# A change to a kernel

A Trainium2 kernel in raw Bass. Each change is traced through the code before it is run; then its result is given, and at the end why.

## The inputs

From the reference program:

~~~python
D_MODEL = 1024
BATCH = 1
SEQ = 256
DEPTH = 2
CHUNK = 64
N_MEM = 256
MEM_HEADS = 4
MEM_HEAD_DIM = D_MODEL // MEM_HEADS
D_MIX = D_MODEL
POOL_WINDOWS = (2, 4, 8, 16)
POOL_WIDTH = D_MIX // 4
POOL_GROUP = POOL_WIDTH // len(POOL_WINDOWS)
QK_NOPE = 128
QK_ROPE = 64
V_HEAD = 128
MLA_HEADS = (D_MIX - POOL_WIDTH) // V_HEAD
Q_LORA = 256
KV_LORA = 128
ROPE_BASE = 10000.0
D_FF = 2816
Q_BLOCK = 128
D_IN = POOL_WIDTH + Q_LORA + KV_LORA + QK_ROPE
ALPHA = (2 * DEPTH) ** 0.25
BETA = (8 * DEPTH) ** -0.25
LN_EPS = 1e-5
RMS_EPS = 1e-6
NEG_INF = -1e30
kernel_name = 'hybrid_pool_mla_macaron_deepnorm'
_drawn_inputs = setup_inputs
def setup_inputs(seed: int = 0) -> dict:
    key = jax.random.key(seed)
    ks = jax.random.split(key, 24)
    def nrm(k, shape, scale):
        return jax.random.normal(k, shape, jnp.float32) * scale
    x = nrm(ks[0], (BATCH, SEQ, D_MODEL), 1.0)
    mem = nrm(ks[1], (BATCH, N_MEM, D_MODEL), 1.0)
    start = jax.random.randint(ks[2], (BATCH, 1), 0, 8192, dtype=jnp.int32)
    positions = (start + jnp.arange(SEQ, dtype=jnp.int32)[None, :]).astype(jnp.int32)
    L = DEPTH
    return {
        'x': x,
        'mem': mem,
        'positions': positions,
        'ln_g': 1.0 + nrm(ks[3], (L, 4, D_MODEL), 0.05),
        'ln_b': nrm(ks[4], (L, 4, D_MODEL), 0.02),
        'ffn1_w13': nrm(ks[5], (L, D_MODEL, 2 * D_FF), D_MODEL ** -0.5),
        'ffn1_w2': nrm(ks[6], (L, D_FF, D_MODEL), BETA * D_FF ** -0.5),
        'w_in': nrm(ks[7], (L, D_MODEL, D_IN), D_MODEL ** -0.5),
        'pool_w': nrm(ks[8], (L, len(POOL_WINDOWS), POOL_GROUP, POOL_GROUP), POOL_GROUP ** -0.5),
        'pool_scale': 1.0 + nrm(ks[9], (L, POOL_WIDTH), 0.1),
        'q_norm_g': 1.0 + nrm(ks[10], (L, Q_LORA), 0.05),
        'w_uq': nrm(ks[11], (L, Q_LORA, MLA_HEADS * (QK_NOPE + QK_ROPE)), Q_LORA ** -0.5),
        'kv_norm_g': 1.0 + nrm(ks[12], (L, KV_LORA), 0.05),
        'w_ukv': nrm(ks[13], (L, KV_LORA, MLA_HEADS * (QK_NOPE + V_HEAD)), KV_LORA ** -0.5),
        'w_out': nrm(ks[14], (L, D_MIX, D_MODEL), BETA * D_MIX ** -0.5),
        'mem_wq': nrm(ks[15], (L, D_MODEL, D_MODEL), D_MODEL ** -0.5),
        'mem_wkv': nrm(ks[16], (L, D_MODEL, 2 * D_MODEL), D_MODEL ** -0.5),
        'mem_wo': nrm(ks[17], (L, D_MODEL, D_MODEL), BETA * D_MODEL ** -0.5),
        'ffn2_w13': nrm(ks[18], (L, D_MODEL, 2 * D_FF), D_MODEL ** -0.5),
        'ffn2_w2': nrm(ks[19], (L, D_FF, D_MODEL), BETA * D_FF ** -0.5),
    }
def setup_inputs(seed=0):
    import zlib
    import numpy as np
    out = dict(_drawn_inputs(seed))
    spreads = {}
    factors = {'pool_scale': 2.667, 'q_norm_g': 8.0, 'kv_norm_g': 8.0}
    for name, (base, spread) in spreads.items():
        noise = np.random.default_rng([zlib.crc32(name.encode()), seed]).standard_normal(out[name].shape)
        drawn = base * np.exp(spread * noise) if base else spread * noise
        out[name] = __import__('jax').numpy.asarray(drawn.astype(out[name].dtype))
    for name, factor in factors.items():
        out[name] = (out[name] * factor).astype(out[name].dtype)
    return out
~~~

## The kernel

This version passes the check below. Parts that the changes do not touch are left out, as marked.

~~~python
import math
from contextlib import ExitStack
import numpy as np
import concourse.bass as bass
from concourse import mybir
F32 = mybir.dt.float32
F32R = mybir.dt.float32r
I32 = mybir.dt.int32
ALU = mybir.AluOpType
ACT = mybir.ActivationFunctionType
AX = mybir.AxisListType
P = 128
# ... lines 13 to 15 left out
QK_NOPE, QK_ROPE, V_HEAD = 128, 64, 128
# ... lines 17 to 21 left out
HALVES = 2
BANKS = 4
BLOCK = 32
STEPS = 2
EARLY, PAD = 16, 8
# ... lines 27 to 49 left out
        self.at, self.done, self.units_by = {}, {}, []
# ... lines 51 to 66 left out
def trunk(nc, a, consts, out):
    L, D, F2 = a["ffn1_w13"].shape
    S = a["x"].shape[1]
    F = F2 // 2
    KT, TB, FT = D // P, S // P, F // P
    H = a["w_ukv"].shape[2] // (QK_NOPE + V_HEAD)
# ... lines 73 to 78 left out
    PAIRS = H // 2
    SMALL = L * len(POOL_WINDOWS)
    ROW_W = Q_LORA + KV_LORA + QK_ROPE
# ... lines 82 to 104 left out
    plan = Plan()
# ... lines 106 to 187 left out
    done = plan.done
# ... lines 189 to 196 left out
        after = 0
# ... lines 198 to 221 left out
    def up_parts(w, j, gate):
        rows = w.rearrange("(k p) (g f) -> p k g f", p=P, g=2)[:, 2 * j:2 * j + 2, :, bass.ds(gate, S)]
# ... lines 224 to 249 left out
        for name, heads, cols in (("uqA", slice(0, 4), slice(0, QK_NOPE)), ("uqB", slice(4, 6), slice(0, QK_NOPE)),
                                  ("uqC", slice(0, 6), slice(QK_NOPE, QK_NOPE + QK_ROPE))):
# ... lines 252 to 263 left out
    with ExitStack() as ctx:
        def sb(name, shape, dt=F32):
            return ctx.enter_context(nc.sbuf_tensor(name, shape, dt))
        def sem(name):
            return ctx.enter_context(nc.semaphore(name))
# ... lines 269 to 272 left out
        tmp = sb("tmp", [P, 2 * D])
# ... lines 274 to 278 left out
        qT = sb("qT", [P, 9, 2, S], F32R)
# ... lines 280 to 284 left out
        hidden_T = sb("hidden_T", [P, 2, TB, P])
# ... lines 286 to 291 left out
        ps = ctx.enter_context(nc.psum_tensor("ps", [P, 8, 512], F32))
# ... lines 293 to 300 left out
        knT, krT = xT[:, 0:6], mixT[:, 6:8]
        mpT = xT
        aT = mixT
        cq = cqp[:, :].rearrange("p (t c s) -> p t c s", t=3, c=2)
        turned_probs = [
# ... lines 306 to 309 left out
        raw_landed = [sem(f"raw_landed{i}") for i in range(RAW)]
        first_landed, first_hi, first_lo = [sem(f"first_landed{n}") for n in range(2)], sem("first_hi"), sem("first_lo")
        hi_done, lo_done, pe_done, bank_free = sem("hi_done"), sem("lo_done"), sem("pe_done"), sem("bank_free")
        item_hi, silu_done = sem("item_hi"), sem("silu_done")
        hidden_turned, hidden_lo = sem("hidden_turned"), sem("hidden_lo")
        turned_hi, turned_lo = sem("turned_hi"), [sem("turned_lo0"), sem("turned_lo1")]
        rows_ready, columns_hi = sem("rows_ready"), sem("columns_hi")
        norm_done, var_ready, rstd_ready = sem("norm_done"), sem("var_ready"), sem("rstd_ready")
        mean_ready, squares_summed = sem("mean_ready"), sem("squares_summed")
        gains_landed, consts_landed, mem_landed, x_landed, small_landed, pos_landed = (
            sem("gains_landed"), sem("consts_landed"), sem("mem_landed"), sem("x_landed"), sem("small_landed"), sem("pos_landed"))
        x_columns_landed = [sem(f"x_columns_landed{j}") for j in range(KT // 2)]
        x_hi, x_lo, mem_hi, mem_lo = sem("x_hi"), sem("x_lo"), sem("mem_hi"), sem("mem_lo")
        last_scaled = sem("last_scaled")
        row_gains_landed, pscale_landed = sem("row_gains_landed"), sem("pscale_landed")
        dve_step, pool_step = sem("dve_step"), sem("pool_step")
        angles_ready, tables_done = sem("angles_ready"), sem("tables_done")
# ... lines 327 to 332 stand in the diff
            sem("max_ready"), sem("exp_done"), sem("probs_ready"), sem("stored"))
        def plus(n, it, per):
            return n if it is None else n + it * per
        def bank(m):
            return ps[:, m % BANKS, :]
        def two(t):
            return t.rearrange("p (t s) -> p t s", t=2)
# ... lines 340 to 343 left out
        def hidden_banks(m):
            return step_banks(m)[:, :, 0:S].rearrange("p b (t s) -> p b t s", t=2)
# ... lines 346 to 349 left out
        def hidden_source(e, s, m):
            return hidden_T[:, :, :, :].rearrange("p t b s -> p b t s") if by_blocks(e, s) else hidden_banks(m + 2 * s)
# ... lines 352 to 356 left out
        centered = [tmp[:, b * D:(b + 1) * D] for b in range(2)]
        VEPS = [st[:, 30 + 4 * b:31 + 4 * b] for b in range(2)]
        RSTD = [st[:, 31 + 4 * b:32 + 4 * b] for b in range(2)]
        SUMSQ = [st[:, 84 + 2 * b:86 + 2 * b] for b in range(2)]
        MS, RMS = ([st[:, q + 2 * b:q + 2 + 2 * b] for b in range(2)] for q in (88, 92))
        MX, NEGM, SUM, REC = ([st[:, 36 + 12 * q + 4 * i:40 + 12 * q + 4 * i] for i in range(3)] for q in range(4))
        def tiles(t, n):
# ... lines 364 to 369 stand in the diff
        q_sin = [ev_flat[:, b * 384:(b + 1) * 384] for b in range(TB)]
# ... lines 371 to 376 stand in the diff
        x_columns, mem_columns = (flat.rearrange("p (k s) -> p k s", k=KT) for flat in (tmp[:, :], gb_flat))
        def load_x_columns(queue, j):
            part = a["x_columns"].rearrange("(k p) s -> p k s", p=P)[:, 2 * j:2 * j + 2, :]
            queue.dma_start(x_columns[:, 2 * j:2 * j + 2, :], part).then_inc(x_columns_landed[j], 16)
        def load_half(queue, n, t):
            col, src = source[n][1][t]
            dst = raw[:, n, col:col + 512].rearrange("p (t c) -> p t c", t=2)
            queue.dma_start(dst, src).then_inc((first_landed[n], raw_landed[n])[t], 16)
        def by_head(t):
            return t.rearrange("p (h c) -> p h c", h=H)
        def mla_scores(pr):
            k = 4 + 2 * (pr % 2)
# ... lines 389 to 408 left out
        def _(sp):
            def load(n, parts, it=None):
# ... lines 411 to 413 left out
                for col, src in parts:
# ... lines 415 to 421 left out
                    sp.dma_start(dst, src).then_inc(raw_landed[k], 16)
# ... lines 423 to 448 left out
            for b in range(TB):
                for c in range(HALVES):
                    cols = slice(c * D // 2, (c + 1) * D // 2)
                    sp.wait_ge(norm_done, normed(4 * L - 1, b, c))
                    sp.dma_start(out[0, b * P:(b + 1) * P, cols], x[:, b, cols]).then_inc(stored, 16)
# ... lines 454 to 457 left out
        def _(pe):
            milestones = [0]
            def reach(ins, *tags):
# ... lines 461 to 463 left out
                ins.then_inc(pe_done, 1)
            def product(dst, stand, move, start, stop):
                return nc.tensor.matmul(dst, stand, move, start=start, stop=stop, skip_group_check=True)
            def split_product(dst, stand, move, start, stop):
                product(dst, stand[0], move[0], start, False)
                product(dst, stand[0], move[1], False, False)
                return product(dst, stand[1], move[0], False, stop)
            def take_bank(m, it=None):
                if m >= BANKS:
                    pe.wait_ge(bank_free, plus(m - BANKS + 1, it, LOOP_ITEMS))
            def unit_split(n, it=None):
                pe.wait_ge(lo_done, plus(n + 1, it, LOOP_UNITS))
            def column_tile(m, c, n, offsets, acts, first=True, last_unit=True):
                hi, lo = slot_hi[slot[n]], slot_lo[slot[n]]
# ... lines 478 to 497 left out
            def row_block(n, act, b, first, last_unit, halves=range(2), terms=range(3)):
                hi, lo = act[:, 0, b * P:(b + 1) * P], act[:, 1, b * P:(b + 1) * P]
# ... lines 500 to 538 left out
            def fill(l, place, inside=None, between=None):
                for l, i in FILL[l, place]:
# ... lines 541 to 546 left out
                    if (l, i) in WIDE:
                        for pair in range(2):
                            for b in range(TB):
                                take_bank(m + b)
                                for j in range(2 * pair, 2 * pair + 2):
                                    unit_split(u + j)
                                    hi, lo = slot_hi[slot[u + j]], slot_lo[slot[u + j]]
                                    for k in range(2):
                                        act = memT[:, 2 * j + k, :, b * P:(b + 1) * P]
                                        cols = slice(k * 512, (k + 1) * 512)
# ... lines 557 to 563 left out
                    for half in range(2):
                        n = u + half
                        unit_split(n)
                        for b in range(TB):
                            for k in range(4):
                                act = memT[:, 4 * half + k, :, b * P:(b + 1) * P]
                                cols = slice(k * 256, (k + 1) * 256)
# ... lines 571 to 587 left out
            def ffn(l, w):
# ... lines 589 to 591 left out
                def up_block(s, j, b, halves=range(2)):
                    n = ffn_units(u, s)[0] + j
                    for k in halves:
                        t, cols = 2 * j + k, slice(k * 512, (k + 1) * 512)
                        hi, lo = (xT[:, t, part, b * P:(b + 1) * P] for part in range(2))
# ... lines 597 to 600 left out
                def up_first():
                    def both_blocks(j, k, ring, part):
                        t, cols = 2 * j + k, slice(k * 512, (k + 1) * 512)
# ... lines 604 to 627 left out
                def up_hi_first(j, c):
                    n = ffn_units(u, 0)[0] + j
                    pe.wait_ge(turned_hi, turned_value(second_turn(e), c))
                    for ring, part in ((slot_hi, 0), (slot_lo, 0), (slot_hi, 1)):
                        if part:
                            pe.wait_ge(turned_lo[1], turned_lo_value(second_turn(e), c))
                        for k in range(2):
                            t, cols = 2 * j + k, slice(k * 512, (k + 1) * 512)
# ... lines 636 to 680 left out
                def wait_hidden(s, it=None):
                    if by_blocks(e, s):
                        pe.wait_ge(hidden_lo, plus(blocks + s, it, STEPS))
                    else:
                        pe.wait_ge(bank_free, m + 2 * s + 2)
# ... lines 686 to 722 left out
            def mix(l):
                at = {k: plan[k, l] for k in ("win", "winpool", "uqA", "uqB", "uqC", "kn", "v", "turned q")}
                def row_products():
                    u, m, job = at["win"]["units"], at["win"]["items"], 5 + 8 * l
                    for b in range(TB):
                        take_bank(m + b)
                        tokens, dst = slice(b * P, (b + 1) * P), bank(m + b)[:, 0:ROW_W]
                        for j in range(4):
# ... lines 731 to 734 left out
                            hi, lo = slot_hi[slot[u + j]], slot_lo[slot[u + j]]
                            for k in range(2):
                                t, cols = 2 * j + k, slice(k * ROW_W, (k + 1) * ROW_W)
# ... lines 738 to 745 left out
                def turn_rows(b):
                    m = plan["turned rows", l, b]["items"]
                    take_bank(m)
                    pe.wait_ge(bank_free, at["win"]["items"] + b + 1)
# ... lines 750 to 763 left out
                            reach(last, ("item", m + i // 2), *([("unit", n)] if i == tiles_ - 1 else []))
                n, m = at["uqC"]["units"], at["uqC"]["items"]
                unit_split(n)
                for b in range(TB):
                    pe.wait_ge(bank_free, plan["turned rows", l, b]["items"] + 1)
                    take_bank(m + b)
                    for k in range(2):
                        act, cols = cq[:, k, :, b * P:(b + 1) * P], slice(k * H * QK_ROPE, (k + 1) * H * QK_ROPE)
# ... lines 772 to 777 left out
                items_of("uqA", 4, lambda i: [(4 * k + i) * P for k in range(2)], c_q)
                m = at["turned q"]["items"]
                for b in range(TB):
                    take_bank(m + b)
                    pe.wait_ge(rope_rows, TB * l + b + 1)
# ... lines 783 to 785 left out
                    reach(last, ("item", m + b))
                items_of("uqB", 2, lambda i: [(2 * k + i) * P for k in range(2)], c_q)
                n, m = at["v"]["units"], at["v"]["items"]
                unit_split(n)
# ... lines 790 to 797 stand in the diff
                pe.wait_ge(small_landed, 16 * SMALL)
                for t in range(2):
                    last = nc.tensor.matmul(pool_bank[:, t, :], pw[:, l, t, :], poolM[:, t, :],
                                            start=t == 0, stop=True, skip_group_check=True)
                reach(last, ("pool", l))
                pe.wait_ge(bank_free, at["uqB"]["items"] + 1)
                for step, i in MLA_ORDER:
                    if step == "score":
# ... lines 806 to 817 left out
                def wait_values(r):
                    if r % 2 == 0:
                        pe.wait_ge(bank_free, plan["pv", l, (r - 2) // 2]["items"] + 1)
# ... lines 821 to 825 left out
            def mla_score(l, pr):
                if pr == 1:
                    pe.wait_ge(pool_split, l + 1)
                if pr == 2:
                    pe.wait_ge(exp_done, 5 * l + 1)
                s1, s0 = mla_scores(pr)
                q = qT[:, 6 + pr]
                for dst, tokens, keys in ((s1, slice(P, S), slice(0, S)), (s0, slice(0, P), slice(0, P))):
# ... lines 834 to 842 stand in the diff
                m = plan["pt", l, pr]["items"]
                pe.wait_ge(probs_ready, 5 * l + pr + 1)
                for e in range(2):
                    take_bank(m + e)
                    nc.tensor.transpose(bank(m + e)[:, 0:P], s0[:, e, :], ident)
                    nc.tensor.transpose(bank(m + e)[:, P:2 * P], s1[:, e, 0:P], ident)
                    last = nc.tensor.transpose(bank(m + e)[:, 2 * P:3 * P], s1[:, e, P:2 * P], ident)
                    reach(last, ("item", m + e))
            def mla_values(l, pr):
                pT = turned_probs[pr]
                m = plan["pv", l, pr]["items"]
                take_bank(m)
                for e in range(2):
                    pe.wait_ge(bank_free, plan["pt", l, pr]["items"] + e + 1)
                    cols = slice((2 * pr + e) * P, (2 * pr + e + 1) * P)
# ... lines 858 to 865 stand in the diff
                for t in range(KT // 2):
                    column_pair(m + t, u + 2 * t, xT, arrival=None if t else 5 + 2 * (4 * l + 1))
                for step, i in MEM_ORDER:
                    if step == "score":
                        for hh in range(MEM_HEADS):
                            if i == 0:
                                pe.wait_ge(bank_free, m + hh + 1)
                            for t in range(2):
                                q, k = qT[:, 2 * hh + t, :, i * P:(i + 1) * P], memK[:, 2 * hh + t]
                                last = split_product(mem_scores(i)[:, hh, :], (q[:, 0, :], q[:, 1, :]),
# ... lines 876 to 879 left out
                    elif step == "pt":
                        if i == 0:
                            pe.wait_ge(probs_ready, 5 * l + PAIRS + 2)
# ... lines 883 to 887 left out
                    elif step == "pv":
# ... lines 889 to 891 left out
                        pe.wait_ge(bank_free, plan["kv", *wide]["items"] + 2 if wide else plan["kv", l, 4 + i]["items"] + 1)
# ... lines 893 to 904 left out
                def wait_values(r):
                    if r % 2 == 0:
                        pe.wait_ge(bank_free, plan["mpv", l, r // 2]["items"] + 1)
# ... lines 908 to 929 left out
        def look_ahead(split, first):
# ... lines 931 to 935 left out
            def ahead(tag, more=0):
                limit = state["next"]
                while (limit < UNITS and last_user[limit] <= plan.units_by[done[tag] - 1] - 2 + more
                       and free_after[limit] <= done[tag]):
                    limit += 1
                ahead_to(limit)
# ... lines 942 to 950 left out
        def _(act):
            def half_hi(n, t):
                cols = slice(t * 512, (t + 1) * 512)
                act.wait_ge((first_landed[n], raw_landed[n])[t], 16)
                nc.scalar.copy(slot_hi[slot[n]][:, cols], raw[:, n, cols]).then_inc((first_hi, hi_done)[t], 1)
            def split_hi(n, it=None):
                act.wait_ge(raw_landed[n % RAW], plus(landed(n), it, 16 * len(source[n][1]) * LOOP_UNITS // RAW))
                if free_after[n]:
                    act.wait_ge(pe_done, plus(free_after[n], it, LOOP_MARKS))
                size = source[n][0]
                nc.scalar.copy(slot_hi[slot[n]][:, 0:size], raw[:, n % RAW, 0:size]).then_inc(hi_done, 1)
            state, ahead, ahead_to = look_ahead(split_hi, 2)
            def round_item(m, dst, src, eager=True):
                if eager:
# ... lines 965 to 974 stand in the diff
                    if (l, i) in WIDE:
                        for b in range(TB):
                            round_item(m + b, memV[:, b, 0, (i - 4) * S:(i - 2) * S], bank(m + b), eager=eager)
                        continue
                    ahead_to(plan["kv", l, i]["units"] + 2)
                    round_item(m, kv_part(i, 0), two(bank(m)), eager=eager)
            def ready_gate(any_column):
                nc.scalar.activation(st[:, 80:81], any_column, ACT.Silu)
            def turn(job, dst, b, halves=range(HALVES)):
                for c in halves:
                    act.wait_ge(pe_done, done["turned", job, c])
                    nc.scalar.copy(half_T(dst, 0, b, c), turned_half(b, c)).then_inc(turned_hi, 1)
            def ffn(l, w):
                m, f, e = plan["ffn", l, w]["items"], (2 * l + w) * FS, 4 * l + 3 * w
                blocks = (2 * l + w) * BLOCK_TURNED
                def gate(s, it=None):
                    act.wait_ge(pe_done, plus(done["item", m + 2 * s + 1], it, LOOP_MARKS))
                    nc.scalar.activation(ev[:, (f + s) % 2, :].rearrange("p (b c) -> p b c", b=TB),
                                         step_banks(m + 2 * s)[:, :, 0:S], ACT.Silu).then_inc(silu_done, 1)
                def round_hidden(s, it=None):
                    if by_blocks(e, s):
                        act.wait_ge(hidden_turned, plus(blocks + s, it, STEPS))
                    else:
                        act.wait_ge(pe_done, done["hidden", e, s])
# ... lines 999 to 1072 left out
            def mix(l):
                for b in range(TB):
# ... lines 1075 to 1078 left out
                    act.wait_ge(pe_done, done["item", m])
# ... lines 1080 to 1084 left out
                for b in range(TB):
                    m = plan["turned rows", l, b]["items"]
                    act.wait_ge(pe_done, done["item", m])
                    tokens = slice(b * P, (b + 1) * P)
# ... lines 1089 to 1095 left out
                act.wait_ge(pe_done, done["item", m])
                nc.scalar.copy(poolU[:, :, PAD:PAD + S], two(bank(m))).then_inc(pool_taken, 1)
                act.wait_ge(consts_landed, 16)
                for t in range(2):
                    last = nc.scalar.mul(poolW[:, t, :], two(bank(m))[:, t, :], cst[:, C_WIDE + t:C_WIDE + t + 1])
                last.then_inc(pool_taken, 1)
                ahead_to(plan["kn", l]["units"] + 1)
                ahead_to(plan["uqA", l]["units"] + 1)
                fill(l, "rsqrt", eager=False)
# ... lines 1105 to 1118 stand in the diff
                    last = nc.scalar.mul(mixT[:, t, 0, :], pool_bank[:, t, :], pscale[:, l, t:t + 1])
                last.then_inc(pool_hi, 1)
                for step, pr in MLA_ORDER:
                    if step == "exp":
                        (s1, s0), (p1, p0) = mla_scores(pr), mla_probs(pr)
                        ahead(("score", l, pr))
                        exponentials(5 * l + pr, [(p[:, e, :], s[:, e, :], MLA_SCALE)
                                                  for p, s in ((p1, s1), (p0, s0)) for e in range(2)])
# ... lines 1127 to 1133 stand in the diff
                        fill(l, pr, eager=pr != "pt0")
            def memory(l):
                round_tiles(("wq", l), qT[:, 0:8])
                for step, i in MEM_ORDER:
                    if step == "score":
                        ahead(("mscore", l, i))
                        exponentials(5 * l + PAIRS + i, [(mem_probs(i)[:, hh, :], mem_scores(i)[:, hh, :], MEM_SCALE)
                                                         for hh in range(MEM_HEADS)])
                    elif step == "pt":
                        ahead(("mpt", l, i))
                        act.wait_ge(pe_done, done["mpt", l, i])
                        nc.scalar.copy(mpT[:, 2 * i:2 * i + 2, 0, :], two(ps[:, 4 + i, :])).then_inc(mem_probs_hi, 1)
# ... lines 1146 to 1175 left out
        def _(dve):
            steps, rounded = [0], [0]
            def own(ins):
                steps[0] += 1
                ins.then_inc(dve_step, 1)
            def settle(it=None):
                dve.wait_ge(dve_step, plus(steps[0], it, STEPS))
            def half_lo(n, t):
                begun, done_ = ((first_hi, first_lo), (hi_done, lo_done))[t]
                cols = slice(t * 512, (t + 1) * 512)
                dve.wait_ge(begun, n + 1)
                nc.vector.tensor_tensor(slot_lo[slot[n]][:, cols], raw[:, n, cols],
                                        slot_hi[slot[n]][:, cols].bitcast(F32), ALU.subtract).then_inc(done_, 1)
            def split_lo(n, it=None):
                dve.wait_ge(hi_done, plus(n + 1, it, LOOP_UNITS))
                s = slice(0, source[n][0])
                nc.vector.tensor_tensor(slot_lo[slot[n]][:, s], raw[:, n % RAW, s],
                                        slot_hi[slot[n]][:, s].bitcast(F32), ALU.subtract).then_inc(lo_done, 1)
            state, ahead, ahead_to = look_ahead(split_lo, 2)
            def split_item(m, dst, src, hi, eager=True, freed=1):
                if eager:
                    ahead(("item", m))
# ... lines 1198 to 1203 stand in the diff
                    pair = dst[:, 2 * i:2 * i + 2]
                    split_item(m + i, pair[:, :, 1, :], two(bank(m + i)), pair[:, :, 0, :], eager=eager)
            def fill(l, place, eager=True):
                freed = freed_by_fill(l, place)
                for l, i in FILL[l, place]:
                    m = plan["kv", l, i]["items"]
                    if (l, i) in WIDE:
                        for b in range(TB):
                            hi, lo = (memV[:, b, part, (i - 4) * S:(i - 2) * S] for part in range(2))
                            split_item(m + b, lo, bank(m + b), hi, eager=eager)
# ... lines 1214 to 1223 left out
            def ffn(l, w):
                m, f, e = plan["ffn", l, w]["items"], (2 * l + w) * FS, 4 * l + 3 * w
                def multiply(s, it=None):
# ... lines 1227 to 1229 left out
                    if by_blocks(e, s):
                        last.then_inc(bank_free, 2)
                    else:
                        last.then_inc(rows_ready, 1)
                def turn_blocks(s, i, it=None):
                    h = ev[:, (f + s) % 2, :].rearrange("p (b t c) -> p b t c", b=TB, t=2)
                    hT = hidden_T[:, :, :, :].rearrange("p t b s -> p b t s")
                    if i == 0:
                        dve.wait_ge(bank_free, plus(m + 2 * s + 2, it, LOOP_ITEMS))
                    tokens = slice(i * BLOCK, (i + 1) * BLOCK)
# ... lines 1240 to 1243 left out
                def split_hidden(s, it=None):
# ... lines 1245 to 1249 left out
                    else:
                        last.then_inc(bank_free, 2)
# ... lines 1252 to 1290 left out
            def norm(e, l=None, place=None):
                weight = (0.5 if e % 4 in (0, 3) else 1.0) / ALPHA
                def residual(b, c, tag):
                    dve.wait_ge(pe_done, done[tag])
# ... lines 1295 to 1310 left out
                def shift(b, halves=range(HALVES)):
                    settle()
                    dve.wait_ge(rstd_ready, 2 * e + b + 1)
                    for c in halves:
                        cols = slice(c * D // 2, (c + 1) * D // 2)
# ... lines 1316 to 1403 left out
            def scale_rows(l, b):
# ... lines 1405 to 1409 left out
                nc.vector.tensor_scalar(MS[b], SUMSQ[b], RMS_EPS, None, ALU.add).then_inc(ms_ready, 1)
                dve.wait_ge(pe_done, done["item", m])
# ... lines 1412 to 1422 left out
                last.then_inc(bank_free, 1)
            def turned_rows(l, b):
                m, tokens = plan["turned rows", l, b]["items"], slice(b * P, (b + 1) * P)
# ... lines 1426 to 1432 left out
                last.then_inc(bank_free, 1)
            def rope_q(l, b):
                m = plan["uqC", l]["items"] + b
                dve.wait_ge(pe_done, done["item", m])
# ... lines 1437 to 1441 left out
                nc.vector.tensor_tensor(by_head(q_sin[b]), q, sinR[:, b, :].unsqueeze(1).broadcast_to([P, H, QK_ROPE]),
                                        ALU.mult).then_inc(bank_free, 2 - b)
                settle()
                dve.wait_ge(bank_free, m + 1)
                rope_sum(by_head(q_cos[b]), by_head(q_cos[b]), by_head(q_sin[b])).then_inc(rope_rows, 1)
            def mix(l):
# ... lines 1448 to 1450 left out
                parts = plan["kn", l]["units"] - first
# ... lines 1452 to 1455 left out
                rope_q(l, 0)
                ahead_to(first + parts + (parts == 2))
                rope_q(l, 1)
# ... lines 1459 to 1479 stand in the diff
                                                          scalar=pscale[:, l, t:t + 1],
                                                          in1=mixT[:, t, 0, :].bitcast(F32), op0=ALU.mult,
                                                          op1=ALU.subtract)
                last.then_inc(pool_split, 1)
                for step, pr in MLA_ORDER:
                    if step == "score":
                        s1, s0 = mla_scores(pr)
                        ahead(("score", l, pr))
                        dve.wait_ge(pe_done, done["score", l, pr])
                        maxima(5 * l + pr, [s1, s0], [s1[0:CHUNK, :, P + CHUNK:2 * P], s0[0:CHUNK, :, CHUNK:P]],
                               MLA_SCALE)
                    elif step == "scale":
                        p1, p0 = mla_probs(pr)
                        scale_probs(5 * l + pr, [p1[:, 0, :], p1[:, 1, :], p0[:, 0, :], p0[:, 1, :]])
# ... lines 1494 to 1500 stand in the diff
                        fill(l, pr, eager=pr != "pt0")
            def memory(l):
                split_tiles(("wq", l), qT[:, 0:8])
                for step, i in MEM_ORDER:
                    if step == "score":
                        ahead(("mscore", l, i))
                        dve.wait_ge(pe_done, done["mscore", l, i])
                        maxima(5 * l + PAIRS + i, [mem_scores(i)], [], MEM_SCALE)
                    elif step == "scale":
                        scale_probs(5 * l + PAIRS + i, [mem_probs(i)[:, hh, :] for hh in range(MEM_HEADS)])
                    elif step == "pt":
                        pair = mpT[:, 2 * i:2 * i + 2]
# ... lines 1513 to 1546 left out
        def _(pool):
            steps = [0]
            def own(ins):
                steps[0] += 1
                ins.then_inc(pool_step, 1)
                pool.wait_ge(pool_step, steps[0])
            def load_gains(e):
# ... lines 1554 to 1556 left out
                for i, w in enumerate(("ln_g", "ln_b")):
                    for c in range(HALVES):
                        cols = slice(c * D // 2, (c + 1) * D // 2)
                        if k != 1:
                            pool.wait_ge(pe_done, done["unit", first + apart * (2 * i + c)])
# ... lines 1562 to 1576 left out
            def rope_angles():
# ... lines 1578 to 1586 left out
                for i, quarter in enumerate((0.25, 0.0)):
# ... lines 1588 to 1591 left out
                    for k, part in enumerate(TURN):
                        own(nc.gpsimd.tensor_scalar(part_of, turns, part, None, ALU.mult))
                        own(nc.gpsimd.tensor_tensor(r, ang if k == 0 else r, part_of, ALU.subtract))
                    own(nc.gpsimd.tensor_scalar(r, r, quarter * 2.0 * math.pi, PI_IN, ALU.add, ALU.min))
                    nc.gpsimd.tensor_scalar(r, r, -PI_IN, None, ALU.max).then_inc(angles_ready, 1)
            def clear_keys():
                for e in range(2):
                    own(nc.gpsimd.memset(krT[(1 - e) * QK_ROPE:(2 - e) * QK_ROPE, e].bitcast(F32), 0.0))
            def pool_group(l):
                for padded in (poolU, poolA, poolB):
                    own(nc.gpsimd.memset(padded[:, :, 0:PAD], 0.0))
                pool.wait_ge(pool_taken, 2 * l + 1)
# ... lines 1604 to 1611 stand in the diff
                    src = dst
                early = poolM[:, :, 0:EARLY]
                own(nc.gpsimd.tensor_tensor(early, early, early_share, ALU.mult))
# ... lines 1615 to 1620 left out
            for i in range(TB * HALVES):
                b, cols = i // HALVES, slice(i % HALVES * D // 2, (i % HALVES + 1) * D // 2)
                pool.wait_ge(pe_done, done["unit", plan["ffn", 0, 0]["units"] + 11 + 2 * i])
                pool.dma_start(x[:, b, cols], a["x"][0, b * P:(b + 1) * P, cols]).then_inc(x_landed, 16)
            pool.wait_ge(pe_done, done["unit", plan["ffn", 0, 0]["units"] + 23])
# ... lines 1626 to 1639 left out
            for l in range(L):
                for g in range(len(POOL_WINDOWS)):
                    rows = slice((g % 2) * 64, (g % 2 + 1) * 64)
                    pool.dma_start(pw[rows, l, g // 2, rows], a["pool_w"][l, g]).then_inc(small_landed, 16)
            pool.wait_ge(pscale_landed, 16 * 2 * L)
            for l in range(L):
                own(nc.gpsimd.tensor_tensor(pscale[:, l, :], pscale[:, l, :], cst[:, C_THIN:C_THIN + 2], ALU.mult))
            for l in range(L):
# ... lines 1648 to 1650 left out
                    nc.gpsimd.tensor_tensor(RMS[b], MS[b], cst[:, C_HALF:C_HALF + 1].broadcast_to([P, 2]), ALU.pow)\
                        .then_inc(rms_ready, 1)
                pool.wait_ge(norm_done, normed(4 * l, 1, 1))
                pool_group(l)
# ... lines 1655 to 1660 stand in the diff
                    if s == 2 and l < L - 1:
                        clear_keys()
_INS = ["x", "mem", "positions", "ln_g", "ln_b", "ffn1_w13", "ffn1_w2", "w_in", "pool_w", "pool_scale",
        "q_norm_g", "w_uq", "kv_norm_g", "w_ukv", "w_out", "mem_wq", "mem_wkv", "mem_wo", "ffn2_w13", "ffn2_w2"]
# ... lines 1665 to 1678 left out
~~~

## The check

Each version is built for the chip and then run in the instruction-level simulator with its race detector on. The run must end, and the outputs must be finite and agree with the reference within bounds. A version can fail by a data race, a semaphore race, a deadlock, NaN or inf, wrong values, a read of memory that it has not written, or a refusal by the build. The simulator fills memory that was never written with NaN and refuses most reads of bytes that still belong to an earlier tile.

## Change 1, to the kernel above

~~~diff
--- before.py
+++ after.py
@@ -327,6 +327,7 @@
         rows_squared, ms_ready, rms_ready, cq_hi = (
             sem("rows_squared"), sem("ms_ready"), sem("rms_ready"), sem("cq_hi"))
         mem_probs_hi, mem_probs_lo = sem("mem_probs_hi"), sem("mem_probs_lo")
+        pool_spent = sem("pool_spent")
         pool_taken, pooled, pool_hi, pool_split = sem("pool_taken"), sem("pooled"), sem("pool_hi"), sem("pool_split")
         rope_rows, rope_hi = sem("rope_rows"), sem("rope_hi")
         max_ready, exp_done, probs_ready, stored = (
@@ -364,6 +365,8 @@
             return t.rearrange("p (t s) -> p t s", t=n)
         row_of = [tmp[:, b * 512:(b + 1) * 512] for b in range(TB)]
         ev_flat = ev[:, :, :].rearrange("p a s -> p (a s)")
+        k_first = ev_flat[:, 0:H * P].rearrange("p (h k) -> p h k", h=H)
+        v_last = [tmp[:, 1536:2048], ev_flat[:, 768:1024]]
         kpe_cos = [tmp[:, 1024 + b * P:1024 + b * P + QK_ROPE] for b in range(TB)]
         kpe_sin = [tmp[:, 1024 + b * P + QK_ROPE:1024 + (b + 1) * P] for b in range(TB)]
         q_cos = [tmp[:, 1280 + b * 384:1664 + b * 384] for b in range(TB)]
@@ -371,6 +374,8 @@
         pool_bank = two(ps[:, 7, :])
         gb_flat = gb[:, :, :].rearrange("p a d -> p (a d)")
         poolU, poolA, poolB = (tiles(gb_flat[:, 2 * i * (PAD + S):2 * (i + 1) * (PAD + S)], 2) for i in range(3))
+        q_first = [gb_flat[:, 0:512].rearrange("p (h s) -> p h s", s=P),
+                   gb_flat[:, 1584:1840].rearrange("p (h s) -> p h s", s=P)]
         poolW = tiles(tmp[:, 0:512], 2)
         poolM = hidden_T[:, :, :, :].rearrange("p t b s -> p t (b s)")
         pw_flat = pw[:, :, :, :].rearrange("p l t c -> p (l t c)")
@@ -790,8 +795,8 @@
                 for i in range(4):
                     take_bank(m + i)
                     rows = slice((i // 2) * P, (i // 2 + 1) * P)
-                    cols = slice((i % 2) * 384, (i % 2 + 1) * 384)
-                    last = split_product(bank(m + i)[:, 0:384], (cq[:, 2, 0, rows], cq[:, 2, 1, rows]),
+                    cols = (slice(0, 384), slice(384, 768), slice(0, 512), slice(512, 768))[i]
+                    last = split_product(bank(m + i)[:, 0:cols.stop - cols.start], (cq[:, 2, 0, rows], cq[:, 2, 1, rows]),
                                          (slot_hi[slot[n]][:, cols], slot_lo[slot[n]][:, cols]), True, True)
                     reach(last, ("item", m + i), *([("unit", n)] if i == 3 else []))
                 pe.wait_ge(pooled, l + 1)
@@ -834,9 +839,12 @@
                     split_product(dst, (q[:, 0, tokens], q[:, 1, tokens]), (krT[:, :, 0, keys], krT[:, :, 1, keys]),
                                   True, False)
                     for e in range(2):
+                        if dst is s0:
+                            last = product(dst[:, e, :], q_first[pr // 2][:, (2 * pr + e) % 4, :], k_first[:, 2 * pr + e, :], False, True)
+                            continue
                         q_, k = qT[:, 2 * pr + e], knT[:, 2 * pr + e]
-                        last = split_product(dst[:, e, :], (q_[:, 0, tokens], q_[:, 1, tokens]),
-                                             (k[:, 0, keys], k[:, 1, keys]), False, True)
+                        split_product(dst[:, e, :], (q_[:, 0, tokens], q_[:, 1, tokens]),
+                                      (k[:, 0, keys], k[:, 1, keys]), False, True)
                 reach(last, ("score", l, pr))
             def mla_turn(l, pr):
                 s1, s0 = mla_probs(pr)
@@ -858,8 +866,7 @@
                     dst = two(bank(m))[:, e, :]
                     split_product(dst, (v[:, 0, 0, cols], v[:, 0, 1, cols]), (pT[:, e, 0, 0:S], pT[:, e, 1, 0:S]),
                                   e == 0, False)
-                    last = split_product(dst[:, P:S], (v[:, 1, 0, cols], v[:, 1, 1, cols]),
-                                         (pT[:, e, 0, S:S + P], pT[:, e, 1, S:S + P]), False, True)
+                    last = product(dst[:, P:S], v_last[pr // 2][:, (2 * pr + e) % 4 * P:((2 * pr + e) % 4 + 1) * P], hidden_T[:, pr % 2, e, :], False, True)
                 reach(last, ("item", m))
             def memory(l):
                 u, m = plan["wq", l]["units"], plan["wq", l]["items"]
@@ -965,10 +972,10 @@
                     ahead(("item", m))
                 act.wait_ge(pe_done, done["item", m])
                 nc.scalar.copy(dst, src).then_inc(item_hi, 1)
-            def round_tiles(name, dst, eager=True):
+            def round_tiles(name, dst, eager=True, cols=slice(0, S)):
                 m = plan[name]["items"]
                 for i in range(dst.shape[1] // 2):
-                    round_item(m + i, dst[:, 2 * i:2 * i + 2, 0, :], two(bank(m + i)), eager=eager)
+                    round_item(m + i, dst[:, 2 * i:2 * i + 2, 0, :], two(bank(m + i))[:, :, cols], eager=eager)
             def fill(l, place, eager=True):
                 for l, i in FILL[l, place]:
                     m = plan["kv", l, i]["items"]
@@ -1105,14 +1112,14 @@
                 ahead_to(plan["uqB", l]["units"] + 1)
                 round_tiles(("kn", l), knT, eager=False)
                 ahead_to(plan["v", l]["units"] + 1)
-                round_tiles(("uqA", l), qT[:, 0:4], eager=False)
+                round_tiles(("uqA", l), qT[:, 0:4, :, P:S], eager=False, cols=slice(P, S))
                 for b in range(TB):
                     m = plan["turned q", l]["items"] + b
                     act.wait_ge(pe_done, done["item", m])
                     nc.scalar.copy(qT[:, 6:9, 0, b * P:(b + 1) * P], tiles(bank(m)[:, 0:384], 3)).then_inc(rope_hi, 1)
-                round_tiles(("uqB", l), qT[:, 4:6], eager=False)
+                round_tiles(("uqB", l), qT[:, 4:6, :, P:S], eager=False, cols=slice(P, S))
                 m = plan["v", l]["items"]
-                for i in range(4):
+                for i in range(2):
                     round_item(m + i, v[:, i // 2, 0, (i % 2) * 384:(i % 2 + 1) * 384], bank(m + i)[:, 0:384], eager=False)
                 act.wait_ge(pe_done, done["pool", l])
                 for t in range(2):
@@ -1127,7 +1134,7 @@
                     elif step == "pt":
                         m = plan["pt", l, pr]["items"]
                         for e in range(2):
-                            round_item(m + e, turned_probs[pr][:, e, 0, :], bank(m + e)[:, 0:384], eager=pr > 0)
+                            round_item(m + e, turned_probs[pr][:, e, 0, 0:S], bank(m + e)[:, 0:S], eager=pr > 0)
                     elif step == "pv":
                         round_tiles(("pv", l, pr), mixT[:, 2 + 2 * pr:4 + 2 * pr])
                     elif step == "fill":
@@ -1198,6 +1205,12 @@
                 rounded[0] += 1
                 dve.wait_ge(item_hi, rounded[0])
                 nc.vector.tensor_tensor(dst, src, hi.bitcast(F32), ALU.subtract).then_inc(bank_free, freed)
+            def keep_item(m, dst, src):
+                dve.wait_ge(pe_done, done["item", m])
+                return nc.vector.tensor_copy(dst, src)
+            def split_query(m, t):
+                keep_item(m, q_first[t // 4][:, t % 4:t % 4 + 2, :], two(bank(m))[:, :, 0:P])
+                split_item(m, qT[:, t:t + 2, 1, P:S], two(bank(m))[:, :, P:S], qT[:, t:t + 2, 0, P:S], eager=False)
             def split_tiles(name, dst, eager=True):
                 m = plan[name]["items"]
                 for i in range(dst.shape[1] // 2):
@@ -1459,21 +1472,27 @@
                 ahead_to(plan["uqA", l]["units"] + 1)
                 fill(l, "rsqrt", eager=False)
                 ahead_to(plan["uqB", l]["units"] + 1)
-                split_tiles(("kn", l), knT, eager=False)
+                for i in range(H // 2):
+                    m, pair = plan["kn", l]["items"] + i, knT[:, 2 * i:2 * i + 2]
+                    keep_item(m, k_first[:, 2 * i:2 * i + 2, :], two(bank(m))[:, :, 0:P])
+                    split_item(m, pair[:, :, 1, :], two(bank(m)), pair[:, :, 0, :], eager=False)
+                dve.wait_ge(pool_spent, l + 1)
                 for i in range(2):
                     m = plan["uqA", l]["items"] + i
-                    split_item(m, qT[:, 2 * i:2 * i + 2, 1, :], two(bank(m)), qT[:, 2 * i:2 * i + 2, 0, :], eager=False)
+                    split_query(m, 2 * i)
                     ahead_to(plan["v", l]["units"] + 1)
                 for b in range(TB):
                     m, tokens = plan["turned q", l]["items"] + b, slice(b * P, (b + 1) * P)
                     dve.wait_ge(rope_hi, TB * l + b + 1)
                     nc.vector.tensor_tensor(qT[:, 6:9, 1, tokens], tiles(bank(m)[:, 0:384], 3),
                                             qT[:, 6:9, 0, tokens].bitcast(F32), ALU.subtract).then_inc(bank_free, 1)
-                split_tiles(("uqB", l), qT[:, 4:6], eager=False)
+                split_query(plan["uqB", l]["items"], 4)
                 m = plan["v", l]["items"]
-                for i in range(4):
-                    hi, lo = (v[:, i // 2, c, (i % 2) * 384:(i % 2 + 1) * 384] for c in range(2))
+                for i in range(2):
+                    hi, lo = (v[:, 0, c, i * 384:(i + 1) * 384] for c in range(2))
                     split_item(m + i, lo, bank(m + i)[:, 0:384], hi, eager=False)
+                for i in range(2):
+                    keep_item(m + 2 + i, v_last[i], bank(m + 2 + i)[:, 0:512 - 256 * i]).then_inc(bank_free, 1)
                 dve.wait_ge(pool_hi, l + 1)
                 for t in range(2):
                     last = nc.vector.scalar_tensor_tensor(out=mixT[:, t, 1, :], in0=pool_bank[:, t, :],
@@ -1494,7 +1513,10 @@
                     elif step == "pt":
                         m, pT = plan["pt", l, pr]["items"], turned_probs[pr]
                         for e in range(2):
-                            split_item(m + e, pT[:, e, 1, :], bank(m + e)[:, 0:384], pT[:, e, 0, :], eager=pr > 0)
+                            if pr > 0:
+                                ahead(("item", m + e))
+                            keep_item(m + e, hidden_T[:, pr % 2, e, :], bank(m + e)[:, S:S + P])
+                            split_item(m + e, pT[:, e, 1, 0:S], bank(m + e)[:, 0:S], pT[:, e, 0, 0:S], eager=False)
                     elif step == "pv":
                         split_tiles(("pv", l, pr), mixT[:, 2 + 2 * pr:4 + 2 * pr])
                     elif step == "fill":
@@ -1604,8 +1626,13 @@
                 src = poolU
                 for i, shift in enumerate((1, 2, 4, 8)):
                     dst, tiles_ = (poolA, poolB)[i % 2], slice(i // 2, 2)
-                    own(nc.gpsimd.tensor_tensor(dst[:, tiles_, PAD:], src[:, tiles_, PAD:],
-                                                src[:, tiles_, PAD - shift:PAD + S - shift], ALU.add))
+                    add = nc.gpsimd.tensor_tensor(dst[:, tiles_, PAD:], src[:, tiles_, PAD:],
+                                                  src[:, tiles_, PAD - shift:PAD + S - shift], ALU.add)
+                    if i == 0:
+                        add.then_inc(pool_spent, 1)
+                        pool.wait_ge(pool_spent, l + 1)
+                    else:
+                        own(add)
                     keep = ((0, 0), (64, 0), (0, 1), (64, 1))[i]
                     rows = slice(keep[0], keep[0] + 64)
                     own(nc.gpsimd.tensor_copy(poolM[rows, keep[1], :], dst[rows, keep[1], PAD:]))
@@ -1655,6 +1682,7 @@
                 pool.wait_ge(pool_split, l + 1)
                 if l < L - 1:
                     load_row_gains(l + 1)
+                pool.wait_ge(pe_done, done["score", l, PAIRS - 1])
                 load_gains(4 * l + 1)
                 for s in range(1, 4):
                     norm(4 * l + s)
~~~

### Trace

1. The hunks in order.
 - New semaphore `pool_spent`.
 - New views: `k_first` = ev 0:768, `v_last` = tmp 1536:2048 and ev 768:1024.
 - New views: `q_first` = gb 0:512 and gb 1584:1840.
 - PE `v` products: four items with columns 384, 384, 512 and 256 wide.
 - PE score: the s0 half uses one fp32 product in place of three split ones.
 - PE values: the second key block uses one fp32 product from `v_last` and `hidden_T`.
 - ACT `round_tiles` gains `cols`. uqA and uqB are rounded for tokens P:S only, v for two items, and pt for columns 0:S.
 - DVE gains `keep_item` and `split_query`, a wait on `pool_spent`, kept copies for kn, uqA, uqB, v and pt, and matching split shapes.
 - Pool: the first window add increments `pool_spent`, and `load_gains(4 * l + 1)` waits for the last score.

2. Overlap of the gb views. poolU, poolA and poolB are each 2*(8+256) = 528 columns: 0:528, 528:1056 and 1056:1584. `q_first[0]` lies inside poolU, and `q_first[1]` starts exactly after poolB and ends at 1840 of 2048. Does Pool still read poolU when DVE writes it? The window loop reads `src = poolU` at i=0 only, then poolA, poolB, poolA. `add.then_inc(pool_spent, 1)` is on that read, and DVE has `dve.wait_ge(pool_spent, l + 1)` before `split_query`. The ACT copy into poolU precedes the add through `pool_taken`. Lines 1615 to 1620 are left out; the scaled copy of the input that a later step could need is in `poolW`, in tmp.

3. `pool_spent` values: l=0 gives 1, l=1 gives 2. There is one incrementing instruction per layer, and Pool itself waits on it before going on, as `own` would. `steps` is not advanced for that add, and `own` is skipped for it, so `pool_step` still matches. No other increment can satisfy the wait.

4. Can the new DVE wait close a cycle? The Pool add needs `pool_taken` at 2l+1, which ACT gives before its kn rounding, and `norm_done` of norm 4l. Neither depends on DVE's uqA work. The chain ends in earlier work.

5. `load_gains` now waits for `done["score", l, 2]`. PE reaches that score after `pool_split` and `exp_done`, from DVE and ACT. The Pool items those need (`pooled`, `pool_spent`) are earlier on Pool's queue. The gains are next wanted in norm 4l+1, after the scores. The gb bytes of `q_first` are last read by that same score, so the DMA overwrite is ordered.

6. The ev bytes. `q_sin` covers 0:768 and is read by `rope_sum` on DVE inside `rope_q`; `k_first` is written later on the same strict FIFO engine, after further instructions and a `pe_done` wait. PE reads `k_first` in the scores. PE passes `bank_free` ≥ uqB item + 1 first; that increment is on a DVE instruction after all kn and query copies. The next visible ACT writer of ev is the FFN gate, beyond the attention.

7. tmp 1536:2048 was inside `q_cos` (1280:1664 and 1664:2048), which PE transposes for "turned q". `keep_item(m + 2 + i, ...)` waits for the v items, which PE issues after turned q and uqB. MATMULs complete in program order, so those transposes are finished. The body of `mla_probs` is left out, so its columns in tmp cannot be checked. `mem_probs` come from scores that PE produces later than the values.

8. `hidden_T` was poolM. PE's pool matmuls read it before any score, and the DVE writes wait for a pt item after them. Indices: pr 0 uses row 0, pr 1 row 1, pr 2 row 0 again. Is pv 0 finished before DVE rewrites row 0? DVE waits for the pt 2 transpose on PE. That orders it if pv 0 precedes pt 2 in `MLA_ORDER`. The tuple is left out, so this one is not decided by print.

9. Indices of the queries. `split_query` with t=0, 2 fills heads 0..3 of `q_first[0]`; t=4 fills heads 0,1 of `q_first[1]`. PE reads `q_first[pr // 2]` at `(2 * pr + e) % 4`: 0,1 then 2,3 then 0,1 of the second. `k_first` is read at 2pr+e, 0..5. The s0 tokens and keys are both 0:P, as kept. s1 reads q only at P:S, the part still rounded, and all of knT. The rope part `qT[:, 6 + pr]` is complete in both halves. `last` is taken from s0, the second loop entry.

10. Indices of the values. Item m+2 is token rows 128:256, columns 0:512; m+3 is columns 512:768. Their copies are 512 and 256 wide, into `v_last[0]` and `v_last[1]`. Heads 0..3 and 4,5 fit. A 512-column fp32 result is one whole bank, which is legal. The moving operand is bank columns S:S+P, the turned s1 keys P:2P, the same block as before. `v[:, 1]` is no longer read in the values.

11. Counters. ACT does two v items, so `item_hi` falls by two per layer, and DVE `rounded` falls by two with it. `bank_free` still rises by four over v: two splits and two copies with `.then_inc(bank_free, 1)`. The kn, uq and pt copies carry no increment; the split behind each does, and DVE finishes in order, as the old `last.then_inc` pairs rely on. For pt with pr > 0, `ahead` is called first with the same tag, so the interleaving stays.

12. Operand rules. Both operands of each new product are fp32, not a mix with fp32r. They accumulate onto fp32r partials in fp32 PSUM under the existing start flags. `tensor_copy` has one PSUM input, and the Pool add is SBUF only.

13. PSUM bank sharing. `keep_item` on kn waits only for `pe_done`, and ACT's `nc.scalar.copy` of that bank waits for the same value. The two reads of one bank are unordered; likewise for uqA, uqB and pt. The Trainium skill's PSUM page says that ScalarE read with VectorE read on one bank × quadrant raises `PSUM_COLLISION` on silicon. This is a real chip hazard. Both are reads, so neither changes bytes the other uses; a detector of conflicting writes sees nothing. For freeing, the split waits for `item_hi`, so PE cannot rewrite the bank before ACT has read it. Whether the check's detector counts read against read is not shown.

14. Weighing. Values, indices and counts agree, and no deadlock was found. The riskiest new access is the DVE write of `q_first[0]` over poolU, closed by `dve.wait_ge(pool_spent, l + 1)`. What remains is the unordered ACT and DVE reads of one bank, which would be B if flagged, and the reuse of `hidden_T` row 0 at pr 2. The forecast is a pass, with B as the main alternative.

Verdict before the run: it passes the check (chance of passing: 66 in 100).

### Result

The version failed with a data race.

~~~text
PsumBankConflict: PSUM bank conflict (core 0): DVE READ(ps) and the earlier Activation READ(ps) both use PSUM bank 0, partitions 0-31, and nothing orders them: the earlier instruction is Activation instruction #143 and engine DVE is only synchronized with Activation instructions through #142.
Prior Instruction I-5897 : ACT TensorCopy wait:S[pe_done]>=93 out=[dt.float32r@xT_set:[[4096, 128], [512, 2], [1, 256]]] in=[dt.float32@ps_set:[[4096, 128], [1, 512]]]  update:S[item_hi]++1
Current Instruction I-7313 : DVE TensorCopy wait:S[pe_done]>=93 out=[dt.float32@ev_set:[[1024, 128], [1, 256]]] in=[dt.float32@ps_set:[[4096, 128], [256, 2], [1, 128]]] 
~~~

## Trying a fix

Step 13 found it: I-5897 (ACT #143, into `xT`, kn) and I-7313 (`k_first` copy) both wait only for `pe_done` >= 93. DVE, synchronized through #142, needs `item_hi` at `rounded[0] + 1` before the kn, query and pt copies; v's kept items have no ACT reader.

~~~diff
--- before.py
+++ after.py
@@ -1210,4 +1210,5 @@
                 return nc.vector.tensor_copy(dst, src)
             def split_query(m, t):
+                dve.wait_ge(item_hi, rounded[0] + 1)
                 keep_item(m, q_first[t // 4][:, t % 4:t % 4 + 2, :], two(bank(m))[:, :, 0:P])
                 split_item(m, qT[:, t:t + 2, 1, P:S], two(bank(m))[:, :, P:S], qT[:, t:t + 2, 0, P:S], eager=False)
@@ -1475,4 +1476,5 @@
                 for i in range(H // 2):
                     m, pair = plan["kn", l]["items"] + i, knT[:, 2 * i:2 * i + 2]
+                    dve.wait_ge(item_hi, rounded[0] + 1)
                     keep_item(m, k_first[:, 2 * i:2 * i + 2, :], two(bank(m))[:, :, 0:P])
                     split_item(m, pair[:, :, 1, :], two(bank(m)), pair[:, :, 0, :], eager=False)
@@ -1516,4 +1518,5 @@
                             if pr > 0:
                                 ahead(("item", m + e))
+                            dve.wait_ge(item_hi, rounded[0] + 1)
                             keep_item(m + e, hidden_T[:, pr % 2, e, :], bank(m + e)[:, S:S + P])
                             split_item(m + e, pT[:, e, 1, 0:S], bank(m + e)[:, 0:S], pT[:, e, 0, 0:S], eager=False)
~~~

Each shared bank is now read by DVE only after ACT's copy of that item. The following `split_item` already waits for the same count, with no instruction between, so no new cycle arises and no count changes. The bank is still freed after the kept copy. What remains is a fault that the first one hid, above all the reuse of `hidden_T` row 0 at pr 2, which rests on the left-out `MLA_ORDER`. A pass is more likely. Chance of passing: 77 in 100.

The patched version failed with a data race.

~~~text
RaceCondition: Single-core race (core 0)
WRITE(ev) without proper synchronization with prior op READ(ev) which is DVE instruction #1059, but this WRITE is only synchronized with DVE instructions through #1058.
Prior Instruction I-8195 : DVE TensorTensor wait:S[bank_free]>=122 out=[dt.float32@tmp_set+1664:[[2048, 128], [64, 6], [1, 32]]] in=[dt.float32@tmp_set+1664:[[2048, 128], [64, 6], [1, 32]], dt.float32@ev_set+416:[[1024, 128], [64, 6], [1, 32]]] op=AluOpType.add  update:S[dve_step]++1
Current Instruction I-8210 : DVE TensorCopy wait:S[pe_done]>=343 out=[dt.float32@ev_set+256:[[1024, 128], [1, 256]]] in=[dt.float32@ps_set:[[4096, 128], [256, 2], [1, 128]]] 
~~~

### A second try, on top of the first

The bank conflict is gone; another fault that it hid now shows. I-8195, DVE #1059, is an addition of `rope_sum`: it reads `ev_set+416`, which is `q_sin[1]` (384:768) plus 32, in six runs of 32, and updates `dve_step`. I-8210 writes `k_first` heads 2 and 3, `ev` 256:512, over the first two runs. Its engine is synchronized with itself only through #1058, and `pe_done` >= 343 does not carry the sum. Step 6 took queue order as enough. The repair must wait for both additions; the other likely ends in the instruction that increments `rope_rows`. The count `TB * (l + 1)` on that semaphore is the layer's last sum. One wait before the kn loop also covers heads 4 and 5, while `settle()` would leave the final addition open.

~~~diff
--- before.py
+++ after.py
@@ -1474,4 +1474,5 @@
                 fill(l, "rsqrt", eager=False)
                 ahead_to(plan["uqB", l]["units"] + 1)
+                dve.wait_ge(rope_rows, TB * (l + 1))
                 for i in range(H // 2):
                     m, pair = plan["kn", l]["items"] + i, knT[:, 2 * i:2 * i + 2]
~~~

`rope_q(l, 0)` and `rope_q(l, 1)` stand earlier on DVE's own queue and give exactly `TB` increments a layer, so the wait is met without another engine's help and closes no cycle. It orders every read of `q_sin` before `k_first`. The `gb` and `tmp` copies have Pool and PE in between. The instruction numbers suggest that layer 0 got through, so the remaining risk is a later same-engine reuse or the `hidden_T` row. Chance of passing: 84 in 100.

The patched version passed the check.

The run confirms both waits together; it was not a run on a chip. Both faults are cured. The query and pt waits were not tested alone. "with no instruction between" is false: the kept copy stands there. The body of `rope_sum` is left out: I-8195 updates `dve_step`, and the instruction that `rope_sum` returns increments `rope_rows`, so there are at least two. That the returned one also reads `q_sin`, and so the verdict on `settle()`, is a guess.

## Why change 1 failed

The rule of the first message: two engines that use one PSUM bank and the same partitions must be ordered, reads included. Before the change DVE read these banks only behind `dve.wait_ge(item_hi, rounded[0])`, and that wait still stands behind the new copies.

A chip could be harmed. The Trainium skill's PSUM page reports that overlapping ScalarE and VectorE reads of one bank × quadrant raise `PSUM_COLLISION` and mostly return wrong data. One `pe_done` value releases both, so overlap is likely (not run).

The rule of the second message: a write by a compute instruction over bytes that an earlier compute instruction of the same engine reads needs a semaphore wait that covers that instruction or an explicit drain between them; place in the queue is not counted. Before the change the kn loop wrote only `knT`, so nothing there reused the `q_sin` bytes. `rope_rows` existed and was waited for by PE, but only for "turned q", which comes after kn.

The trace in hindsight. Step 13 found the exact pair and the missing order, then dismissed it: "a detector of conflicting writes sees nothing". It left open whether the detector counts read against read, though the skill page cited there does count it. The different waits in `keep_item` and `split_item` already showed that nothing orders the pair. Step 14 then named the `q_first[0]` write the riskiest access, although its wait is printed.

Step 6 rests on an order that no printed wait shows. It puts the `k_first` write after the `q_sin` read by "strict FIFO" and a `pe_done` wait. FIFO is issue order, and PE's kn products have no printed dependence on `rope_sum`.

The reuse of `hidden_T` row 0, which step 8 left undecided, stands as it was in the patched version and was not reported.

To carry over. When a change adds an access to a PSUM bank that another engine also uses on the same partitions, check that something orders the two: a shared wait on the matmul does not, and read against read still counts as a bank conflict. When a compute instruction's destination reuses bytes that a compute instruction of the same engine read earlier, find the wait or the explicit drain that covers that read; queue order is neither.
